# A change to a kernel

A Trainium2 kernel in raw Bass. Each change is traced through the code before it is run; then its result is given, and at the end why.

## The inputs

From the reference program:

~~~python
D_MODEL = 1024
BATCH = 1
SEQ = 256
DEPTH = 1
HEAD_DIM = 64
D_MIX = D_MODEL
GDN_HEADS = (D_MIX // 2) // HEAD_DIM
GDN_WIDTH = GDN_HEADS * HEAD_DIM
SWA_Q_HEADS = (D_MIX - GDN_WIDTH) // HEAD_DIM
SWA_KV_HEADS = 2
SWA_GROUP = SWA_Q_HEADS // SWA_KV_HEADS
SWA_WIDTH = SWA_Q_HEADS * HEAD_DIM
SWA_KV_WIDTH = SWA_KV_HEADS * HEAD_DIM
WINDOW = 128
CONV_WIDTH = 4
CHUNK = 64
D_FF = ((8 * D_MODEL // 3 + 255) // 256) * 256
PROJ_WIDTH = 4 * GDN_WIDTH + 2 * GDN_HEADS + SWA_WIDTH + 2 * SWA_KV_WIDTH
EPS = 1e-6
DEPTH_2 = 2
N_MIXERS = 2
N_HEADS = 16
HEAD_DIM_2 = D_MODEL // N_HEADS
CONV_WIDTH_2 = 3
BRANCHES = ((128, 1), (512, 4), (2048, 16))
NUM_BUCKETS = 32
MAX_DISTANCE = 2048
D_FF_2 = ((8 * D_MODEL // 3 + 255) // 256) * 256
NEG_INF = -1e30
_drawn_inputs = setup_inputs
def setup_inputs(seed=0):
    out = dict(first_inputs(seed))
    for name, value in second_inputs(seed + 1).items():
        if name != "x":
            out[name + "_2"] = value
    return out
def setup_inputs(seed=0):
    import zlib
    import numpy as np
    out = dict(_drawn_inputs(seed))
    spreads = {}
    factors = {'q_norm_w': 3.393, 'k_norm_w': 3.835, 'rel_bias_2': 3.025, 'sinks': 6.881}
    for name, (base, spread) in spreads.items():
        noise = np.random.default_rng([zlib.crc32(name.encode()), seed]).standard_normal(out[name].shape)
        drawn = base * np.exp(spread * noise) if base else spread * noise
        out[name] = __import__('jax').numpy.asarray(drawn.astype(out[name].dtype))
    for name, factor in factors.items():
        out[name] = (out[name] * factor).astype(out[name].dtype)
    return out
~~~

## The kernel

This version passes the check below. Parts that the changes do not touch are left out, as marked.

~~~python
from contextlib import ExitStack
import numpy as np
import concourse.bass as bass
from concourse import mybir
F32, F32R = mybir.dt.float32, mybir.dt.float32r
ALU, ACT, AX = mybir.AluOpType, mybir.ActivationFunctionType, mybir.AxisListType
P = 128
T = 256
TT = T // P
HALF = P // 2
D = 1024
KD = D // P
# ... lines 13 to 54 left out
    at, n = {}, 0
    for w in range(FFN_BASE[0]):
        n += 1
        at[w] = n
# ... lines 59 to 78 left out
    at = {w: w % 3 for w in range(FFN_BASE[0])}
# ... lines 80 to 87 left out
SLOT = slots()
# ... lines 89 to 93 left out
    out, at = {}, 0
# ... lines 95 to 108 left out
class Semaphores:
    def __init__(self, new):
        self.x_lower_loaded = new("x_lower_loaded")
        self.x_upper_loaded = new("x_upper_loaded")
        self.ada_used = new("ada_used")
        self.rows_summed = new("rows_summed")
        self.rows_copied = new("rows_copied")
# ... lines 116 to 122 left out
        self.t5_loaded = new("t5_loaded")
# ... lines 124 to 130 left out
        self.mod_ready = new("mod_ready")
# ... lines 132 to 134 left out
        self.lo_ready = new("lo_ready")
        self.block_used = new("block_used")
# ... lines 137 to 148 left out
        self.y_turned = new("y_turned")
        self.staged_act = new("staged_act")
        self.staged_dve = new("staged_dve")
        self.x_ready = new("x_ready")
        self.squared = new("squared")
        self.sumsq_ready = new("sumsq_ready")
        self.inv_ready = new("inv_ready")
# ... lines 156 to 161 stand in the diff
        self.gab_lo = new("gab_lo")
        self.gab_product = new("gab_product")
        self.gab_copied = new("gab_copied")
        self.gab_ready = new("gab_ready")
        self.gate_exp = new("gate_exp")
        self.gate_dve = new("gate_dve")
        self.gate_done = new("gate_done")
# ... lines 169 to 173 left out
        self.pad_ready = new("pad_ready")
# ... lines 175 to 247 left out
        self.t5_psum = new("t5_psum")
        self.t5_row = new("t5_row")
def build(nc, stream, x_in, consts_in, vectors_in, gab_in, t5_onehot, t5_log, rel_bias, out):
    t5_scratch = nc.dram_tensor("t5_scratch", (16, 384), F32, kind="Internal")
    with ExitStack() as ctx:
        s = Semaphores(lambda name: ctx.enter_context(nc.semaphore(name)))
        ada_landed = [ctx.enter_context(nc.semaphore(f"ada_landed{i}")) for i in range(4)]
        raw_landed = [ctx.enter_context(nc.semaphore(f"raw_landed{i}")) for i in range(RING)]
        def sb(name, shape, dt=F32, stack=ctx):
            return stack.enter_context(nc.sbuf_tensor(name, shape, dt))
# ... lines 258 to 262 left out
        nt = sb("norm_tmp", [P, KD, T])
# ... lines 264 to 269 left out
        mods = sb("mods", [P, 48])
        a1 = sb("a1", [P, 8])
# ... lines 272 to 282 left out
        def normed(n):
            return [h_parts[:, at:at + KD * T].rearrange("p (k t) -> p k t", k=KD) for at in (H_SHIFT[n], H_SHIFT[n] + KD * T)]
        h_hi, h_lo = normed(0)
# ... lines 286 to 291 left out
        ident, tri, future, headsel, ones = (const(n) for n in ("ident", "tri", "future", "headsel", "ones"))
        level_mask = [consts[:, C_AT["levels"][0] + P * i:C_AT["levels"][0] + P * (i + 1)] for i in range(NEXP + 1)]
        with ExitStack() as one:
            def p1(name, shape, dt=F32):
                return sb(name, shape, dt, one)
            kqb = p1("keys_queries", [P, 12, T])
            zT = p1("zT", [P, 4, T])
            kbgT, qdT = (p1(n, [P, 4, P]) for n in ("kbgT", "qdT"))
            kd = p1("kd", [P, 512])
            vb = p1("vb", [P, TT, 512])
            AT, X, qkT, XT = (p1(n, [P, 4, 4 * P]) for n in ("AT", "X_inv", "qkT", "XT"))
            inv_b = p1("inv_b", [P, 4 * 4 * P])
            inv_p = p1("inv_p", [P, 4 * 4 * P])
            qs = p1("qs", [P, 4, T])
            ks = p1("ks", [P, T])
# ... lines 307 to 312 stand in the diff
            gt = p1("gate_tmp", [P, 8, TT * 8])
            beta, g, Gs, coefk, coefq = (p1(n, [P, TT * 8]) for n in ("beta", "g", "Gs", "coefk", "coefq"))
            kds = p1("kds", [P, 2, 8])
            hs = p1("head_stat", [P, 3, TT * 16])
            ss = p1("swa_stat", [P, 3, TT * 10])
            os_ = p1("out_stat", [P, 3, TT * 8])
            rb = p1("rel_bias_sb", [32, 16])
            c_columns = p1("c_columns", [P, 8, 32])
        sc1 = nt[:, 0:6, :].rearrange("p a b -> p (a b)").rearrange("p (h c) -> p h c", h=4)
        eg = pT1[:, :, :].rearrange("p a b -> p (a b)")[:, 0:512].rearrange("p (a b) -> p a b", a=4)
        flat = lambda b: b.rearrange("p a b -> p (a b)")
        mod_rows = [[inv_b[:, 1024 * i + 512 * u:1024 * i + 512 * u + 512] for u in range(2)] for i in range(2)]
        ada_raw = [flat(AT), flat(qkT), flat(X), flat(kqb[:, 0:8, :])]
# ... lines 326 to 328 left out
        oh = XT[0:32, 2, 0:384]
# ... lines 330 to 335 left out
        pad = inv_p[:, 1024:1024 + 2 * 259].rearrange("p (a b) -> p a b", a=2)
# ... lines 337 to 368 left out
        A = [acc[:, 512 * i:512 * (i + 1)] for i in range(4)]
        B = [ctx.enter_context(nc.psum_tensor(f"bank{i}", [P, 512], F32)) for i in range(4, 8)]
        STAT = B[2]
# ... lines 372 to 399 left out
        shift2 = mods[:, 24:32]
# ... lines 401 to 408 left out
        def high_of(w):
            return pieces_of((w_hi, w_hi2), w)
        def low_of(w):
            return pieces_of((w_lo, w_lo2), w)
        def raw_of(r):
            return raw[:, r % RING, :].rearrange("p (k c) -> p k c", k=KD)
        def row_pieces(tiles, w, k, c):
            if SLOT[w] == 2:
                return tiles[0][:, 2, D * k + 512 * c:D * k + 512 * c + 512]
# ... lines 418 to 423 left out
        @block.sync
        def _(sp):
            def load(i):
                if i >= RING:
                    kind, n, _ = LOADS[i - RING]
                    if kind == "w":
                        sp.wait_ge(s.lo_ready, n + 1)
# ... lines 431 to 450 stand in the diff
            for i, (c, t) in enumerate(BY_TOKENS):
                if i < 3:
                    sp.wait_ge(s.staged_act, i + 1)
                else:
                    sp.wait_ge(s.staged_dve, 1)
                sp.dma_start(out[:, 4 * c:4 * c + 4, P * t:P * t + P],
                             stage[:, 4 * c:4 * c + 4, P * t:P * t + P]).then_inc(s.out_stored, 16)
            sp.wait_ge(s.out_stored, 16 * 4)
        @block.gpsimd
        def _(pool):
            pool.memset(c_columns[:, :, :], 0.0).then_inc(s.pool_zeroed, 1)
            pool.memset(zero_r[:, :].bitcast(F32), 0.0).then_inc(s.pool_zeroed, 1)
            pool.memset(pad[:, :, 0:3], 0.0).then_inc(s.pool_zeroed, 1)
# ... lines 464 to 508 left out
        def _(act):
# ... lines 510 to 517 left out
            act.dma_start(oh, t5_onehot).then_inc(s.t5_loaded, 16)
            act.dma_start(rb[:, :], rel_bias).then_inc(s.t5_loaded, 16)
            act.dma_start(t5l, t5_log).then_inc(s.t5_loaded, 16)
            def hi(w):
                r = weight_load(w)
                act.wait_ge(raw_landed[r % RING], (r // RING + 1) * 16)
                if FORMER[w] is not None:
                    act.wait_ge(s.block_used, STEP[FORMER[w]])
                act.activation(high_of(w), raw_of(r), ACT.Copy).then_inc(s.hi_ready, 1)
            def squares(n):
                link(act.activation(root_tmp[:, :], ones, ACT.Sqrt))
                for m in range(KD):
# ... lines 530 to 533 left out
                    act.activation(nt[:, m, :], x[:, m, :], ACT.Square).then_inc(s.squared, 1)
                    if n and m == KD - 3:
                        hi(FFN_BASE[0] + 1)
            def root(n):
                act.wait_ge(s.inv_ready, n + 1)
                act.activation(rms[:, :], inv[:, :], ACT.Sqrt).then_inc(s.rms_ready, 1)
                if n in (2, 4):
                    act.wait_ge(s.rstd_ready, ROWED.index(n) + 1)
                    act.activation(rrow[:, :], B[3][:, 256:512], ACT.Copy).then_inc(s.row_copied, 1)
# ... lines 543 to 552 stand in the diff
            act.activation(c_act[:, :], vecs("c"), ACT.Silu).then_inc(s.c_act, 1)
# ... lines 554 to 577 stand in the diff
                act.activation(dest[w], cacc.rearrange("p (a b) -> p a b", a=2), ACT.Silu).then_inc(s.feature_ready, 1)
                if w < 4:
                    act.wait_ge(s.feature_ready, w + 1)
                    act.activation(head_sq[w].rearrange("p (a b) -> p a b", a=2), dest[w], ACT.Square).then_inc(s.head_squared, 1)
            for w in range(6):
                hi(w + 2)
                act.wait_ge(s.block_used, w + 1)
                if w == 0:
# ... lines 586 to 592 stand in the diff
                    act.wait_ge(s.gab_product, 1)
                    act.activation(gabT, B[0][0:16, 0:T], ACT.Copy).then_inc(s.gab_copied, 1)
                if w == 2:
                    act.wait_ge(s.gate_dve, 1)
                    act.activation(gt[:, 1, :], gt[:, 0, :], ACT.Exp).then_inc(s.gate_exp, 1)
                    act.activation(gt[:, 3, :], gt[:, 2, :], ACT.Exp).then_inc(s.gate_exp, 1)
                    act.activation(gt[:, 4, 0:8], vecs("a_log"), ACT.Exp).then_inc(s.gate_exp, 1)
                    act.wait_ge(s.gate_dve, 2)
                    act.activation(gt[:, 5, :], gt[:, 7, :], ACT.Ln).then_inc(s.gate_exp, 1)
            two = lambda b: b.rearrange("p (a b) -> p a b", a=2)
            def window_queries(w):
                act.wait_ge(s.block_used, w + 1)
                act.activation(qs[:, 2 * (w - 6):2 * (w - 6) + 2, :], two(A[w % 4]), ACT.Copy).then_inc(s.proj_evac, 1)
                act.activation(head_sq[w - 2], A[w % 4], ACT.Square).then_inc(s.head_squared, 1)
            def gates(w):
                act.wait_ge(s.block_used, w + 1)
                act.activation(zT[:, 2 * (w - 9):2 * (w - 9) + 2, :], two(A[w % 4]), ACT.Copy).then_inc(s.proj_evac, 1)
# ... lines 610 to 619 left out
            act.wait_ge(s.block_used, 9)
            act.activation(ks[:, :], A[0][:, 0:256], ACT.Copy).then_inc(s.proj_evac, 1)
            act.activation(swa_vT, A[0][:, 256:512], ACT.Copy).then_inc(s.proj_evac, 1)
# ... lines 623 to 633 left out
            act.activation(vs[:, :, :].rearrange("p t c -> p (t c)"), A[3][:, 0:T], ACT.Copy).then_inc(s.v_ready, 1)
            gates(10)
            def exps(a, sc, hhs=range(4)):
                st = soft_of(a)
                act.wait_ge(s.negmax_ready, 2 * a + hhs[0] // 2 + 1 if a < 2 else a + 3)
                for hh in hhs:
                    for part, (c0, c1) in enumerate(((0, 256), (256, 384))):
                        act.activation(sc[:, hh, c0:c1], sc[:, hh, c0:c1], ACT.Exp,
                                       bias=st[:, 1, 2 * hh + part:2 * hh + part + 1],
# ... lines 643 to 651 left out
            def probs_copy(a, bank, pT):
                if a == 0:
                    act.wait_ge(s.row_scaled, 2)
                for hh in range(4):
                    act.wait_ge(s.ptrans_ready, 4 * a + hh + 1)
                    act.activation(pT[:, hh, :], bank[hh][:, 0:384], ACT.Copy).then_inc(s.ptrans_copied, 1)
            def pv_high(a, bank, dst):
                act.wait_ge(s.pv_ready, a + 1)
                act.activation(dst, bank.rearrange("p (a b) -> p a b", a=2), ACT.Copy).then_inc(s.pv_hi, 1)
            def compact_copy(l, p):
                act.wait_ge(s.xc_ready, 2 * (l - 1) + p + 1)
                act.activation(XC[:, p, :], B[2 + p][:, :], ACT.Copy).then_inc(s.xc_copied, 1)
            def below_copy(l, p):
                act.wait_ge(s.p_ready, 2 * (l - 1) + p + 1)
                act.activation(Pm[:, p, :], B[p][:, 0:256], ACT.Copy).then_inc(s.p_copied, 1)
            def corner_copy(p):
                act.wait_ge(s.p_ready, 2 * (NEXP - 1) + p + 1)
                act.activation(Pm6[p], B[p][HALF:P, :], ACT.Copy).then_inc(s.corner_copied, 1)
            def full_copy(n, gi, bank):
                act.wait_ge(s.xf_ready, n)
                act.activation(X[:, gi, :], bank[:, :], ACT.Copy).then_inc(s.xf_copied, 1)
            for gi in range(4):
                act.wait_ge(s.xtr_ready, gi + 1)
                act.activation(X[:, gi, :].rearrange("p (i lo hi) -> p i lo hi", lo=4, hi=32),
                               big(f"tr{gi}")[:, :].rearrange("p (i hi lo) -> p i lo hi", lo=4, hi=32), ACT.Copy).then_inc(s.x_copied, 1)
# ... lines 677 to 704 left out
            act.activation(u0, B[0][:, :], ACT.Copy).then_inc(s.u_copied, 1)
# ... lines 706 to 708 left out
            for par in range(2):
                rows = slice(64 * par, 64 * par + 64)
                act.activation(oT[rows, :, 0:P], B[2 + par][rows, :].rearrange("p (a b) -> p a b", a=4), ACT.Copy).then_inc(s.o_copied, 1)
            act.wait_ge(s.vn_ready, 1)
            act.activation(vn, B[0][:, :], ACT.Copy).then_inc(s.vn_copied, 1)
            act.wait_ge(s.o1_ready, 1)
            for par in range(2):
                rows = slice(64 * par, 64 * par + 64)
                act.activation(oT[rows, :, P:T], B[par][rows, :].rearrange("p (a b) -> p a b", a=4), ACT.Copy).then_inc(s.o_copied, 1)
# ... lines 718 to 721 left out
            for i in range(2):
                act.wait_ge(s.o_gated, i + 1)
                act.activation(h_hi[:, 2 * i:2 * i + 2, :], oT[:, 2 * i:2 * i + 2, :], ACT.Copy).then_inc(s.o_hi_done, 1)
            hi(14)
            hi(15)
            def silu(f, j, t):
                act.wait_ge(s.block_used, STEP[f, j, t])
# ... lines 729 to 732 left out
            def hid_high(f, j):
                act.wait_ge(s.ht_ready, JF * f + j + 1)
                act.activation(hid_parts(j)[0].rearrange("p a b -> p (a b)"), B[2][:, :], ACT.Copy).then_inc(s.hid_hi_ready, 1)
            def spread(f, half):
                act.wait_ge(s.bc_ready, f + half + 1)
                act.activation(along[:, 512 * half:512 * half + 512], B[3][:, :], ACT.Copy).then_inc(s.bc_copied, 1)
# ... lines 739 to 744 left out
            def turn(n):
                link(act.activation(root_tmp[:, :], ones, ACT.Sqrt))
                for k in range(KD):
                    act.wait_ge(s.x_turned, 4 * (n - 2) + k // 2 + 1)
                    act.activation(normed(n)[0][:, k, :], turned(n, k), ACT.Identity, scale=norm_scale[n][:, k:k + 1]).then_inc(s.h_hi_ready, 1)
# ... lines 750 to 754 left out
            def ffn(f, following):
# ... lines 756 to 761 left out
                for j in range(JF):
# ... lines 763 to 770 left out
                    if f + j == 0:
                        act.wait_ge(s.h_lo_ready, 8 * 2)
                        for i, (c, t) in enumerate(BY_FEATURES):
                            act.wait_ge(s.xt_psum, i + 1)
                            act.activation(xt[:, t, 512 * c:512 * c + 512], A[2 * c + t], ACT.Copy).then_inc(s.xt_copied, 1)
# ... lines 776 to 790 left out
            for i in range(4):
# ... lines 792 to 798 left out
                act.activation(o_hi[:, 2 * i:2 * i + 2, :], yb, ACT.Copy).then_inc(s.by_hi, 1)
# ... lines 800 to 804 left out
            for i in range(5):
# ... lines 806 to 812 left out
                if i < 4:
                    hi(w + 5)
                    hi(w + 6)
                    act.wait_ge(s.block_used, STEP[w + 2])
                    for t in range(TT):
                        act.activation(v2[:, i % 2, t, :], A[2][:, 256 * t:256 * t + 256], ACT.Copy, scale=rms[:, t:t + 1]).then_inc(s.v_scaled, 1)
# ... lines 819 to 831 left out
            for i, (c, t) in enumerate(BY_TOKENS[0:3]):
                act.wait_ge(s.y_turned, i + 1)
                act.activation(stage[:, 4 * c:4 * c + 4, P * t:P * t + P], Bs[(2, 3, 0)[i]].rearrange("p (k c) -> p k c", k=4),
                               ACT.Copy).then_inc(s.staged_act, 1)
        @block.vector
        def _(dve):
# ... lines 838 to 842 left out
            def lo(w):
                dve.wait_ge(s.hi_ready, w)
                dve.tensor_tensor(low_of(w), raw_of(weight_load(w)), high_of(w), ALU.subtract).then_inc(s.lo_ready, 1)
            def accumulate(m):
# ... lines 847 to 853 left out
                if part < 2:
# ... lines 855 to 858 left out
                    else:
                        dve.scalar_tensor_tensor(out=new, in0=raw[:, r % RING, :], scalar=c_act[:, k:k + 1],
                                                 in1=old, op0=ALU.mult, op1=ALU.add).then_inc(s.mod_accumulated, 1)
# ... lines 862 to 865 left out
                else:
                    link(dve.scalar_tensor_tensor(out=mod_acc, in0=lower, scalar=c_act[:, 2 * k:2 * k + 1],
                                                  in1=mod_acc, op0=ALU.mult, op1=ALU.add))
                dve.scalar_tensor_tensor(out=mod_acc, in0=upper, scalar=c_act[:, 2 * k + 1:2 * k + 2],
                                         in1=mod_acc, op0=ALU.mult, op1=ALU.add).then_inc(s.mod_accumulated, 1)
            def modulation(part):
# ... lines 872 to 875 left out
                ins = dve.tensor_tensor(mods[:, m0:m0 + n], mod_bank[part][:, 480:480 + n], vec[:, b0:b0 + n], ALU.add)
                if part % 2 == 0:
                    link(ins)
                    ins = dve.scalar_tensor_tensor(out=a2[:, :], in0=mods[:, 32:40], scalar=1.0, in1=vecs("norm2"),
                                                   op0=ALU.add, op1=ALU.mult)
                ins.then_inc(s.mod_ready, 1)
            def inverse_mean(n):
                dve.wait_ge(s.sumsq_ready, n + 1)
                link(dve.tensor_scalar(ms[:, :], B[3][:, 0:TT], 1.0 / D, EPS, ALU.mult, ALU.add))
# ... lines 885 to 904 stand in the diff
                rstd = B[3][:, 256:512]
                def scaled(k):
                    dve.scalar_tensor_tensor(out=nt[:, k, :], in0=x[:, k, :], scalar=a2[:, k:k + 1],
                                             in1=rstd, op0=ALU.mult, op1=ALU.mult).then_inc(s.t_ready, 1)
                def low(k):
                    dve.wait_ge(s.h_hi_ready, 8 + k + 1)
                    dve.scalar_tensor_tensor(out=normed(1)[1][:, k, :], in0=nt[:, k, :], scalar=shift2[:, k:k + 1],
                                             in1=normed(1)[0][:, k, :], op0=ALU.add, op1=ALU.subtract).then_inc(s.h_lo_ready, 1)
# ... lines 913 to 917 left out
            def residual(last):
                for m in range(KD):
                    if m < KD - 2:
                        dve.wait_ge(s.acc_tile_done, m // 2 + 1)
                    else:
                        dve.wait_ge(s.block_used, last + 1)
                    if m == 0:
                        dve.wait_ge(s.mod_ready, 5)
                    dve.scalar_tensor_tensor(out=x[:, m, :], in0=acc[:, 256 * m:256 * m + 256], scalar=gate1[:, m:m + 1], in1=x[:, m, :],
                                             op0=ALU.mult, op1=ALU.add).then_inc(s.x_ready, 1)
# ... lines 928 to 932 left out
            link(dve.tensor_scalar(b_scale[:, :], vecs("b_ada")[:, 8:16], 1.0, None, ALU.add))
            inverse_mean(0)
            dve.wait_ge(s.rstd_ready, 1)
            for k in range(KD):
                dve.tensor_tensor(nt[:, k, :], x[:, k, :], B[3][:, 256:512], ALU.mult).then_inc(s.x_scaled, 1)
            def first_lows(quarters):
                r = weight_load(0)
                for q in quarters:
                    part = slice(2 * q, 2 * q + 2)
# ... lines 942 to 966 stand in the diff
                    dve.wait_ge(s.cum_ready, 1)
                    link(dve.tensor_copy(Gs[:, :], STAT[:, 32:48]))
                    dve.tensor_tensor(kds[:, 0, :], STAT[:, 48:56], Gs[:, 0:8], ALU.subtract).then_inc(s.decay_dve, 1)
                lo(w + 2)
                if w < 6:
                    dve.wait_ge(s.pad_ready, w + 1)
                    if w:
                        dve.wait_ge(s.feature_ready, w)
                    tile0 = (4, 6, 0, 2, 8, 10)[w]
                    for mt in range(2):
                        o = cacc[:, 256 * mt:256 * mt + 256]
                        cw = V_AT["conv_w"][0] + 4 * (tile0 + mt)
                        dve.tensor_scalar(o, pad[:, mt, 0:256], vec[:, cw:cw + 1], None, ALU.mult).then_inc(s.dve_step, 1)
                        steps[0] += 1
                    for tap in range(1, 4):
                        for mt in range(2):
                            o = cacc[:, 256 * mt:256 * mt + 256]
                            cw = V_AT["conv_w"][0] + 4 * (tile0 + mt) + tap
# ... lines 985 to 1002 left out
                if w == 2:
                    dve.wait_ge(s.t5_psum, 1)
                    dve.wait_ge(s.t5_loaded, 48)
                    dve.tensor_tensor(t5r[:, :], B[1][0:16, 0:384], t5l, ALU.add).then_inc(s.t5_row, 1)
                    dve.wait_ge(s.gate_exp, 3)
                    dve.tensor_scalar(gt[:, 7, :], gt[:, 3, :], 1.0, None, ALU.add).then_inc(s.gate_dve, 1)
# ... lines 1009 to 1023 left out
            two = lambda b: b[:, :].rearrange("p (a b) -> p a b", a=2)
# ... lines 1025 to 1063 left out
            def decay(gi):
# ... lines 1065 to 1070 left out
                dve.tensor_tensor(four(DT[:, gi, :]), four(DT[:, gi, :]), future.unsqueeze(1).broadcast_to([P, 4, P]),
                                  ALU.add).then_inc(s.d_shifted, 1)
# ... lines 1073 to 1095 left out
            for gi in range(4):
                dve.wait_ge(s.x_masked, gi + 1)
                dve.tensor_tensor(four(XT[:, gi, :]), ident.unsqueeze(1).broadcast_to([P, 4, P]), four(XT[:, gi, :]),
                                  ALU.subtract).then_inc(s.xt_ready, 1)
# ... lines 1100 to 1139 left out
            def pv_low(a, bank, dst, high):
                dve.wait_ge(s.pv_hi, a + 1)
                dve.tensor_tensor(dst, bank.rearrange("p (a b) -> p a b", a=2), high, ALU.subtract).then_inc(s.pv_lo, 1)
            softmax_max(0, A, sc1, range(2))
            for l in range(1, NEXP):
                now, then = X_of[l], X_of[l + 1]
                for p in range(2):
                    dve.wait_ge(s.qt_ready, 2 * (l - 1) + p + 1)
                    for par, q in enumerate((B[p][:, 256:512], B[2 + p][:, 0:256])):
                        old, new = blocks_of_parity(now, p, par), blocks_of_parity(then, p, par)
                        if now is then:
                            dve.tensor_tensor(new[:, :, 0:HALF], old[:, :, 0:HALF], q.rearrange("p (q c) -> p q c", q=4),
                                              ALU.subtract).then_inc(s.x_updated, 1)
# ... lines 1153 to 1201 left out
            for i in range(2):
                dve.wait_ge(s.o_hi_done, i + 1)
                dve.tensor_tensor(h_lo[:, 2 * i:2 * i + 2, :], oT[:, 2 * i:2 * i + 2, :], h_hi[:, 2 * i:2 * i + 2, :],
                                  ALU.subtract).then_inc(s.o_lo_done, 1)
# ... lines 1206 to 1213 left out
            def add_piece(r, i, c, t, last):
                if i < 3:
                    dve.wait_ge(s.acc_tile_done, 3 * r + i + 1)
                else:
                    dve.wait_ge(s.block_used, STEP[last])
                piece = xt[:, t, 512 * c:512 * c + 512]
                bank = acc_of[r][2 * c + t]
                if r == 1:
# ... lines 1222 to 1225 left out
                    dve.tensor_tensor(piece, hid, piece, ALU.add).then_inc(s.xt_done, 1)
                else:
                    dve.tensor_tensor(piece, bank, piece, ALU.add).then_inc(s.xt_done, 1)
            def turn(n, last):
                def low(k):
                    dve.wait_ge(s.h_hi_ready, 8 * n + 2 * (k // 2) + 2)
                    high, low = normed(n)
                    dve.scalar_tensor_tensor(out=low[:, k, :], in0=turned(n, k), scalar=norm_scale[n][:, k:k + 1],
                                             in1=high[:, k, :], op0=ALU.mult, op1=ALU.subtract).then_inc(s.h_lo_ready, 1)
# ... lines 1235 to 1255 left out
            def hid_low(f, j):
                high, low = hid_parts(j)
                dve.wait_ge(s.hid_hi_ready, JF * f + j + 1)
                dve.tensor_tensor(low.rearrange("p a b -> p (a b)"), B[2][:, :], high.rearrange("p a b -> p (a b)"),
                                  ALU.subtract).then_inc(s.hid_lo_ready, 1)
# ... lines 1261 to 1293 left out
            for i in range(4):
# ... lines 1295 to 1301 left out
                dve.wait_ge(s.block_used, STEP[w + 1])
                link(dve.tensor_tensor(two(c_sb), two(conv_banks[i % 2][1]), both(rrow2[:, :]), ALU.mult))
                lo(w + 5)
                dve.wait_ge(s.block_used, STEP[w + 2])
                cu_in = cu[:, :, 2:T + 2]
                dve.tensor_tensor(cu_in, two(c_sb), two(conv_banks[i % 2][2]), ALU.mult).then_inc(s.cu_ready, 1)
# ... lines 1308 to 1322 left out
                dve.tensor_tensor(o_lo[:, 2 * i:2 * i + 2, :], yb, o_hi[:, 2 * i:2 * i + 2, :], ALU.subtract).then_inc(s.by_lo, 1)
# ... lines 1324 to 1330 left out
            for i in range(5):
# ... lines 1332 to 1334 left out
                if i < 4:
# ... lines 1336 to 1341 left out
                    dve.wait_ge(s.block_used, STEP[w])
# ... lines 1343 to 1349 left out
                if i < 4:
                    dve.wait_ge(s.block_used, STEP[w + 1])
                    dve.tensor_tensor(k2[:, i % 2, :, :], two(A[1]), both(rrow[:, :]), ALU.mult).then_inc(s.qk_scaled, 1)
# ... lines 1353 to 1381 left out
        def _(pe):
            def mm(o, l, r, start, stop):
                return pe.matmul(o, l, r, start=start, stop=stop, skip_group_check=True)
            def by_halves(o, l, r, start, stop):
                for par in range(2):
                    half = slice(HALF * par, HALF * par + HALF)
                    ins = mm(o[half, :], l[:, half], r, start, stop)
                return ins
            def three(o, wh, wl, xh, xl, first, last):
# ... lines 1391 to 1415 stand in the diff
                wl = low_of(w)
                order = [(k, mt) for k in range(KD) for mt in range(2)] if n is not None else \
                    [(k, mt) for mt in range(2) for k in range(KD)]
                for k, mt in order:
                    if n is not None and mt == 0:
                        if k == 2 and after_two is not None:
                            after_two()
                        pe.wait_ge(s.h_lo_ready, 8 * n + k + 1)
                    if halfway is not None and mt == 1 and k == 0:
                        halfway()
                    c = slice(P * mt, P * mt + P)
                    ins = three(bank[:, 256 * mt:256 * mt + 256], wh[:, k, c], wl[:, k, c], h_hi[:, k, :], h_lo[:, k, :],
                                k == 0 and mt == 0, k == KD - 1)
                ins.then_inc(s.block_used, 1)
            def row_block(w, oh_, ol_, k0, first=False, n=None, tiles=range(KD)):
                pe.wait_ge(s.lo_ready, w + 1)
                wh, wl = high_of(w), low_of(w)
                for m in tiles:
                    c = slice(P * (m % 2), P * (m % 2) + P)
# ... lines 1435 to 1442 left out
                if tiles[-1] == KD - 1:
                    ins.then_inc(s.block_used, 1)
            def token_rows(w, oh_, ol_, k0, banks, order=BY_FEATURES, first=False, r=None, halfway=None, before_last=None):
                pe.wait_ge(s.lo_ready, w + 1)
                for i, (c, t) in enumerate(order):
# ... lines 1448 to 1452 left out
                    bank = banks[2 * c + t] if SLOT[w] == 2 else banks[2 * c + t].rearrange("p (a b) -> p a b", a=2)
                    for k in range(2):
                        oh, ol = oh_[:, k0 + k, tok], ol_[:, k0 + k, tok]
                        wh, wl = row_pieces((w_hi, w_hi2), w, k, c), row_pieces((w_lo, w_lo2), w, k, c)
# ... lines 1457 to 1461 left out
                ins.then_inc(s.block_used, 1)
            def turn(n, half):
                pe.wait_ge(s.xt_done, 4 * (n - 2) + 2 * half + 2)
                for k in range(4 * half, 4 * half + 4):
# ... lines 1466 to 1469 left out
            def square_sums(n, m):
                pe.wait_ge(s.squared, 8 * n + m + 1)
                for t in range(TT):
                    ins = by_halves(B[3][:, t:t + 1], nt[:, m, P * t:P * t + P], ones, m == 0 and t == 0, m == KD - 1)
                return ins
            def sums(n, m0=0):
                for m in range(m0, KD):
                    ins = square_sums(n, m)
                ins.then_inc(s.sumsq_ready, 1)
            def rstd(n):
                pe.wait_ge(s.rms_ready, n + 1)
                for t in range(TT):
# ... lines 1482 to 1502 stand in the diff
                    mm(A[3], zero_r[:, 0:P], zero_r[:, :], True, True)
# ... lines 1504 to 1527 stand in the diff
                    ins = by_halves(mod_bank[part][:, 480 + j:481 + j], mod_accs[part][:, P * j:P * j + P], ones, True, True)
                if columns[-1] == (15, 15, 7, 7)[part]:
                    ins.then_inc(s.mod_summed, 1)
            def head_sums(src, tiles, col, width):
                for t in range(TT):
                    for i in range(tiles):
                        o = STAT[:, col + t * width + 2 * i:col + t * width + 2 * i + 2]
                        ins = by_halves(o, src(i, t), headsel, True, True)
                return ins
            def wait_bank(w):
                v = w - 4
                if 0 <= v < 6:
                    pe.wait_ge(s.pad_ready, v + 1)
                elif v >= 6:
# ... lines 1542 to 1562 stand in the diff
                    ins.then_inc(s.gab_ready, 1)
                if w == 4:
                    pe.wait_ge(s.masks_loaded, 16)
                    pe.wait_ge(s.gate_done, 1)
                    for t in range(TT):
                        mm(STAT[:, 32 + 8 * t:40 + 8 * t], tri, g[:, 8 * t:8 * t + 8], True, True)
                    mm(STAT[:, 48:56], ones.broadcast_to([P, P]), g[:, 0:8], True, True).then_inc(s.cum_ready, 1)
# ... lines 1570 to 1666 left out
            def scores(a, bank, q, k):
                for b in range(2):
# ... lines 1669 to 1673 left out
                    for own in (True, False):
                        for hh in (2 * b, 2 * b + 1):
# ... lines 1676 to 1678 left out
                            else:
                                mm(bank[hh][:, 256:384], q(b)[r, 0:P], k(b)[r, 0:P], True, True).then_inc(s.scores_ready, 1)
# ... lines 1681 to 1862 left out
            def gate_up(f, j, t, after_two=None):
                w, n = gate_block(f, j), 2 * f + 1
                wh, wl = pair_of((w_hi, w_hi2), w), pair_of((w_lo, w_lo2), w)
# ... lines 1866 to 1870 left out
                tok, bank = slice(P * t, P * t + P), two(B[t])
# ... lines 1872 to 1947 left out
            for i in range(5):
# ... lines 1949 to 1952 left out
                if i < 4:
# ... lines 1954 to 1958 left out
                    wh = high_of(w + 2)
                    wl = low_of(w + 2)
# ... lines 1961 to 2011 left out
def lay_out(v):
# ... lines 2013 to 2019 left out
    w_in, w_out, ada = v["w_in"][0], v["w_out"][0], v["w_ada"][0]
# ... lines 2021 to 2042 left out
    stream = []
# ... lines 2044 to 2048 left out
        k, at = n - MOD_START[part], MOD_COLS[part]
# ... lines 2050 to 2090 left out
~~~

## The check

Each version is built for the chip and then run in the instruction-level simulator with its race detector on. The run must end, and the outputs must be finite and agree with the reference within bounds. A version can fail by a data race, a semaphore race, a deadlock, NaN or inf, wrong values, a read of memory that it has not written, or a refusal by the build. The simulator fills memory that was never written with NaN and refuses most reads of bytes that still belong to an earlier tile.

## Change 1, to the kernel above

~~~diff
--- before.py
+++ after.py
@@ -156,6 +156,13 @@
         self.rms_ready = new("rms_ready")
         self.rstd_ready = new("rstd_ready")
         self.t_ready = new("t_ready")
+        self.plain_hi = new("plain_hi")
+        self.plain_lo = new("plain_lo")
+        self.plain_used = new("plain_used")
+        self.shift_hi = new("shift_hi")
+        self.shift_lo = new("shift_lo")
+        self.shift_summed = new("shift_summed")
+        self.bias_ready = new("bias_ready")
         self.h_hi_ready = new("h_hi_ready")
         self.h_lo_ready = new("h_lo_ready")
         self.gab_hi = new("gab_hi")
@@ -307,6 +314,8 @@
             vs = p1("vs", [P, TT, P])
             pT1 = p1("probsT1", [P, 4, 384])
             second_ident = p1("second_ident", [P, HALF])
+            shift_parts = p1("shift_parts", [P, KD, 2], F32R)
+            first_bias = p1("first_bias", [P, 4])
             gab_w = p1("gab_w", [P, KD * 16])
             gab_wh = p1("gab_wh", [P, KD * 16], F32R)
             gab_wl = p1("gab_wl", [P, KD * 16], F32R)
@@ -431,20 +440,22 @@
                     else:
                         sp.wait_ge(s.mod_accumulated, n - MOD_START[1] + 1)
                 sp.dma_start(raw[:, i % RING, :], stream[LOADS[i][2]]).then_inc(raw_landed[i % RING], 16)
-            def load_ada(half, i):
-                if half:
-                    sp.wait_ge(s.ada_used, i + 1)
-                k, c = 4 * (i % 2), 512 * half + (D if i < 2 else 0)
-                sp.dma_start(ada_raw[i].rearrange("p (k c) -> p k c", k=4),
-                             stream[k:k + 4, :, c:c + 512].rearrange("k p c -> p k c")).then_inc(ada_landed[i], 16)
+            def load_ada(i):
+                if i >= 4:
+                    sp.wait_ge(s.ada_used, i - 3)
+                k, c = 4 * (i % 2), 512 * (i // 2 % 2) + (D if i < 4 else 0)
+                sp.dma_start(ada_raw[i % 4].rearrange("p (k c) -> p k c", k=4),
+                             stream[k:k + 4, :, c:c + 512].rearrange("k p c -> p k c")).then_inc(ada_landed[i % 4], 16)
             sp.dma_start(x[:, 0:4, :], x_in[:, 0:4, :]).then_inc(s.x_lower_loaded, 16)
             sp.dma_start(x[:, 4:8, :], x_in[:, 4:8, :]).then_inc(s.x_upper_loaded, 16)
-            for i in range(4):
-                load_ada(0, i)
+            load_ada(0)
+            load_ada(1)
             load(0)
+            load_ada(2)
+            load_ada(3)
             load(1)
-            for i in range(4):
-                load_ada(1, i)
+            for i in range(4, 8):
+                load_ada(i)
             sp.wait_ge(ada_landed[2], 32)
             for i in range(2, len(LOADS)):
                 load(i)
@@ -543,10 +554,7 @@
             def h_high(n, ks=range(KD)):
                 for k in ks:
                     act.wait_ge(s.t_ready, 8 * n + k + 1)
-                    if n:
-                        act.activation(normed(n)[0][:, k, :], nt[:, k, :], ACT.Identity, bias=shift2[:, k:k + 1]).then_inc(s.h_hi_ready, 1)
-                    else:
-                        act.activation(normed(n)[0][:, k, :], nt[:, k, :], ACT.Copy).then_inc(s.h_hi_ready, 1)
+                    act.activation(normed(n)[0][:, k, :], nt[:, k, :], ACT.Identity, bias=shift2[:, k:k + 1]).then_inc(s.h_hi_ready, 1)
             act.wait_ge(s.vectors_loaded, 16)
             act.wait_ge(s.pool_zeroed, 1)
             act.activation(c_columns[:, :, 0], vecs("c"), ACT.Silu).then_inc(s.c_act, 1)
@@ -554,24 +562,34 @@
             act.wait_ge(s.consts_loaded, 16)
             squares(0)
             root(0)
-            def mod_rows_copy(half, u):
-                act.wait_ge(s.ada_used, 4 * half + 2 * u + 2)
-                act.activation(mod_rows[half][u], B[u][:, :], ACT.Copy).then_inc(s.rows_copied, 1)
-            mod_rows_copy(0, 0)
+            def mod_rows_copy(q):
+                act.wait_ge(s.ada_used, 2 * q + 2)
+                act.activation(mod_rows[q // 2][q % 2], B[q % 2][:, :], ACT.Copy).then_inc(s.rows_copied, 1)
+            def plain_high(ks):
+                for k in ks:
+                    act.wait_ge(s.t_ready, k + 1)
+                    act.activation(h_hi[:, k, :], nt[:, k, :], ACT.Copy).then_inc(s.plain_hi, 1)
+            mod_rows_copy(0)
             r = weight_load(0)
             act.wait_ge(raw_landed[r % RING], (r // RING + 1) * 16)
             for q in range(4):
                 act.activation(high_of(0)[:, 2 * q:2 * q + 2, :], raw_of(r)[:, 2 * q:2 * q + 2, :], ACT.Copy).then_inc(s.first_hi, 1)
-                if q == 1:
-                    mod_rows_copy(0, 1)
+            plain_high(range(4))
+            mod_rows_copy(1)
             hi(1)
-            h_high(0, range(4))
+            plain_high(range(4, KD))
             act.dma_start(consts[:, N_FIRST:], consts_in[:, N_FIRST:]).then_inc(s.masks_loaded, 16)
             act.wait_ge(s.gab_loaded, 16)
             act.activation(gab_wh[:, :], gab_w[:, :], ACT.Copy).then_inc(s.gab_hi, 1)
-            mod_rows_copy(1, 0)
-            mod_rows_copy(1, 1)
-            h_high(0, range(4, KD))
+            mod_rows_copy(2)
+            act.wait_ge(s.mod_ready, 3)
+            act.activation(shift_parts[:, 0:4, 0], mods[:, 0:4], ACT.Copy).then_inc(s.shift_hi, 1)
+            mod_rows_copy(3)
+            act.wait_ge(s.mod_ready, 4)
+            act.activation(shift_parts[:, 4:8, 0], mods[:, 4:8], ACT.Copy).then_inc(s.shift_hi, 1)
+            act.wait_ge(s.plain_used, 1)
+            for k in range(KD):
+                act.activation(h_hi[:, k, :], nt[:, k, :], ACT.Identity, bias=mods[:, k:k + 1]).then_inc(s.h_hi_ready, 1)
             dest = [kT[:, 0:2, :], kT[:, 2:4, :], qT[:, 0:2, :], qT[:, 2:4, :], vT[:, 0:2, :], vT[:, 2:4, :]]
             def feature(w):
                 act.wait_ge(s.conv_done, w + 1)
@@ -586,7 +604,14 @@
                     act.wait_ge(s.pool_zeroed, 3)
                 if w:
                     act.wait_ge(s.conv_done, w)
-                act.activation(pad[:, :, 3:259], A[w % 4].rearrange("p (a b) -> p a b", a=2), ACT.Copy).then_inc(s.pad_ready, 1)
+                if w < 2:
+                    act.wait_ge(s.bias_ready, 1)
+                    for mt in range(2):
+                        ins = act.activation(pad[:, mt, 3:259], A[w][:, 256 * mt:256 * mt + 256], ACT.Identity,
+                                             bias=first_bias[:, 2 * w + mt:2 * w + mt + 1])
+                    ins.then_inc(s.pad_ready, 1)
+                else:
+                    act.activation(pad[:, :, 3:259], A[w % 4].rearrange("p (a b) -> p a b", a=2), ACT.Copy).then_inc(s.pad_ready, 1)
                 if w:
                     feature(w - 1)
                 if w == 0:
@@ -885,20 +910,26 @@
                 dve.reciprocal(inv[:, :], ms[:, :]).then_inc(s.inv_ready, 1)
             def first_scaled(k):
                 dve.wait_ge(s.x_scaled, k + 1)
-                dve.tensor_scalar(nt[:, k, :], nt[:, k, :], a1[:, k:k + 1], mods[:, k:k + 1], ALU.mult, ALU.add).then_inc(s.t_ready, 1)
+                dve.wait_ge(s.mod_ready, k // 4 + 1)
+                dve.tensor_scalar(nt[:, k, :], nt[:, k, :], a1[:, k:k + 1], None, ALU.mult).then_inc(s.t_ready, 1)
+            def plain_low(k):
+                dve.wait_ge(s.plain_hi, k + 1)
+                dve.tensor_tensor(h_lo[:, k, :], nt[:, k, :], h_hi[:, k, :], ALU.subtract).then_inc(s.plain_lo, 1)
             def first_low(k):
                 dve.wait_ge(s.h_hi_ready, k + 1)
-                dve.tensor_tensor(h_lo[:, k, :], nt[:, k, :], h_hi[:, k, :], ALU.subtract).then_inc(s.h_lo_ready, 1)
+                dve.scalar_tensor_tensor(out=h_lo[:, k, :], in0=nt[:, k, :], scalar=mods[:, k:k + 1],
+                                         in1=h_hi[:, k, :], op0=ALU.add, op1=ALU.subtract).then_inc(s.h_lo_ready, 1)
             def first_scales(half):
-                c, at = slice(4 * half, 4 * half + 4), 480 + 8 * half
-                dve.wait_ge(s.rows_summed, 2 * half + 1)
+                c, at = slice(4 * half, 4 * half + 4), 480 + 4 * half
+                dve.wait_ge(s.rows_summed, half + 1)
                 link(dve.tensor_tensor(a1[:, c], STAT[:, at:at + 4], b_scale[:, c], ALU.add))
                 dve.tensor_tensor(a1[:, c], a1[:, c], vecs("norm1")[:, c], ALU.mult).then_inc(s.mod_ready, 1)
             def first_shifts(half):
-                c, at = slice(4 * half, 4 * half + 4), 484 + 8 * half
-                dve.wait_ge(s.rows_summed, 2 * half + 2)
+                c, at = slice(4 * half, 4 * half + 4), 488 + 4 * half
+                dve.wait_ge(s.rows_summed, half + 3)
                 dve.tensor_tensor(mods[:, c], STAT[:, at:at + 4], vecs("b_ada")[:, c], ALU.add).then_inc(s.mod_ready, 1)
-                dve.wait_ge(s.mod_ready, 2 * half + 2)
+                dve.wait_ge(s.shift_hi, half + 1)
+                dve.tensor_tensor(shift_parts[:, c, 1], mods[:, c], shift_parts[:, c, 0], ALU.subtract).then_inc(s.shift_lo, 1)
             def h_parts_2():
                 dve.wait_ge(s.rstd_ready, 2)
                 dve.wait_ge(s.mod_ready, 6)
@@ -942,25 +973,30 @@
                     dve.wait_ge(s.first_hi, q + 1)
                     dve.tensor_tensor(low_of(0)[:, part, :], raw_of(r)[:, part, :], high_of(0)[:, part, :],
                                       ALU.subtract).then_inc(s.first_lo if q < 3 else s.lo_ready, 1)
+            first_lows((0, 1))
             first_scales(0)
-            first_lows((0, 1))
-            first_shifts(0)
             for k in range(4):
                 first_scaled(k)
                 if k:
-                    first_low(k - 1)
-            first_low(3)
+                    plain_low(k - 1)
+            plain_low(3)
             first_lows((2, 3))
+            first_scales(1)
+            for k in range(4, KD):
+                first_scaled(k)
+                if k > 4:
+                    plain_low(k - 1)
+            plain_low(KD - 1)
             lo(1)
             dve.wait_ge(s.gab_hi, 1)
             dve.tensor_tensor(gab_wl[:, :], gab_w[:, :], gab_wh[:, :], ALU.subtract).then_inc(s.gab_lo, 1)
-            first_scales(1)
+            first_shifts(0)
             first_shifts(1)
-            for k in range(4, KD):
-                first_scaled(k)
-                if k > 4:
-                    first_low(k - 1)
-            first_low(KD - 1)
+            dve.wait_ge(s.plain_used, 1)
+            for k in range(KD):
+                first_low(k)
+            dve.wait_ge(s.shift_summed, 1)
+            dve.tensor_reduce(first_bias[:, :], A[3][:, 0:8].rearrange("p (n two) -> p n two", two=2), AX.X, ALU.add).then_inc(s.bias_ready, 1)
             for w in range(6):
                 if w == 5:
                     dve.wait_ge(s.masks_loaded, 16)
@@ -1391,25 +1427,31 @@
                 mm(o, wh, xh, first, False)
                 mm(o, wh, xl, False, False)
                 return mm(o, wl, xh, False, last)
-            def column_half(w, bank, ks, after_one=None):
-                if w or ks[0]:
-                    pe.wait_ge(s.lo_ready, w + 1)
+            def column_half(w, bank, ks):
                 wh = high_of(w)
                 wl = low_of(w)
+                if w:
+                    pe.wait_ge(s.lo_ready, w + 1)
                 for k in ks:
-                    if k == 1 and after_one is not None:
-                        after_one()
                     if w == 0 and k in (0, 2, 4):
                         pe.wait_ge(s.first_lo, k // 2 + 1)
                     elif w == 0 and k == 6:
                         pe.wait_ge(s.lo_ready, 1)
-                    pe.wait_ge(s.h_lo_ready, k + 1)
+                    pe.wait_ge(s.plain_lo, k + 1)
                     for mt in range(2):
                         c = slice(P * mt, P * mt + P)
                         ins = three(bank[:, 256 * mt:256 * mt + 256], wh[:, k, c], wl[:, k, c], h_hi[:, k, :], h_lo[:, k, :],
                                     k == 0 and mt == 0, k == KD - 1)
-                if ks[-1] == KD - 1:
-                    ins.then_inc(s.block_used, 1)
+                return ins
+            def shift_products(w, ks):
+                wh, wl = high_of(w), low_of(w)
+                pe.wait_ge(s.shift_lo, ks[-1] // 4 + 1)
+                for k in ks:
+                    for mt in range(2):
+                        c, o = slice(P * mt, P * mt + P), A[3][:, 4 * w + 2 * mt:4 * w + 2 * mt + 2]
+                        mm(o, wh[:, k, c], shift_parts[:, k, :], w + k + mt == 0, False)
+                        ins = mm(o, wl[:, k, c], shift_parts[:, k, :], False, k == KD - 1)
+                return ins
             def column_block(w, bank, n=None, halfway=None, after_two=None):
                 pe.wait_ge(s.lo_ready, w + 1)
                 wh = high_of(w)
@@ -1482,21 +1524,21 @@
                     ins = mm(B[3][:, 256 + P * t:256 + P * t + P], rms[:, t:t + 1].broadcast_to([P, P]), ident, True, True)
                 ins.then_inc(s.rstd_ready, 1)
             two = lambda b: b[:, :].rearrange("p (a b) -> p a b", a=2)
-            def ada(half, i):
-                pe.wait_ge(ada_landed[i], 16 * (half + 1))
-                if half and i % 2 == 0:
-                    pe.wait_ge(s.rows_copied, 1 + i // 2)
+            def ada(i):
+                pe.wait_ge(ada_landed[i % 4], 16 * (i // 4 + 1))
+                if i >= 4 and i % 2 == 0:
+                    pe.wait_ge(s.rows_copied, i // 2 - 1)
                 for k in range(4):
-                    ins = mm(B[i // 2][32 * k:32 * k + 32, :], c_columns[:, 4 * (i % 2) + k, :],
-                             ada_raw[i][:, 512 * k:512 * k + 512], i % 2 == 0, i % 2 == 1)
+                    ins = mm(B[i // 2 % 2][32 * k:32 * k + 32, :], c_columns[:, 4 * (i % 2) + k, :],
+                             ada_raw[i % 4][:, 512 * k:512 * k + 512], i % 2 == 0, i % 2 == 1)
                 ins.then_inc(s.ada_used, 1)
-            def row_sums(half, u):
-                pe.wait_ge(s.rows_copied, 2 * half + u + 1)
-                if half + u:
-                    pe.wait_ge(s.mod_ready, 2 * half + u)
+            def row_sums(q):
+                pe.wait_ge(s.rows_copied, q + 1)
+                if q:
+                    pe.wait_ge(s.mod_ready, q)
                 for j in range(4):
-                    at = 480 + 8 * half + 4 * u + j
-                    ins = mm(STAT[:, at:at + 1], mod_rows[half][u][:, P * j:P * j + P], ones, True, True)
+                    at = 480 + 4 * q + j
+                    ins = by_halves(STAT[:, at:at + 1], mod_rows[q // 2][q % 2][:, P * j:P * j + P], ones, True, True)
                 ins.then_inc(s.rows_summed, 1)
             def warm(n):
                 for _ in range(n):
@@ -1504,24 +1546,32 @@
             pe.wait_ge(s.consts_loaded, 16)
             pe.wait_ge(s.c_act, 1)
             pe.wait_ge(s.pool_zeroed, 2)
-            ada(0, 0)
+            ada(0)
             sums(0)
-            ada(0, 1)
+            ada(1)
             rstd(0)
-            ada(0, 2)
             pe.wait_ge(s.x_scaled, 1)
-            row_sums(0, 0)
-            ada(0, 3)
-            warm(4)
-            row_sums(0, 1)
+            row_sums(0)
             warm(6)
             column_half(0, A[0], range(4))
-            ada(1, 0)
-            ada(1, 1)
-            ada(1, 2)
-            row_sums(1, 0)
-            ada(1, 3)
-            column_half(1, A[1], range(4), lambda: row_sums(1, 1))
+            ada(2)
+            ada(3)
+            warm(2)
+            row_sums(1)
+            warm(6)
+            column_half(0, A[0], range(4, KD))
+            ada(4)
+            column_half(1, A[1], range(4))
+            ada(5)
+            row_sums(2)
+            column_half(1, A[1], range(4, KD)).then_inc(s.plain_used, 1)
+            ada(6)
+            shift_products(0, range(4))
+            ada(7)
+            shift_products(1, range(4))
+            row_sums(3)
+            shift_products(0, range(4, KD)).then_inc(s.block_used, 1)
+            shift_products(1, range(4, KD)).then_inc(s.block_used, 1)
             def modulation(part, columns=range(16)):
                 pe.wait_ge(s.mod_accumulated, MOD_START[part + 1] - MOD_START[1])
                 for j in columns:
@@ -1542,21 +1592,18 @@
                     pe.wait_ge(s.proj_evac, v - 5)
             def project(w, halfway=None):
                 wait_bank(w)
-                if w < 2:
-                    column_half(w, A[w], range(4, KD))
-                else:
-                    column_block(w, A[w % 4], halfway=halfway)
-            for w in range(6):
+                column_block(w, A[w % 4], halfway=halfway)
+            pe.wait_ge(s.gab_lo, 1)
+            for k in range(KD):
+                pe.wait_ge(s.h_lo_ready, k + 1)
+                a, b = gab_wh[:, 16 * k:16 * k + 16], gab_wl[:, 16 * k:16 * k + 16]
+                ins = three(B[0][0:16, 0:T], a, b, h_hi[:, k, :], h_lo[:, k, :], k == 0, k == KD - 1)
+            ins.then_inc(s.gab_product, 1)
+            pe.wait_ge(s.t5_loaded, 48)
+            mm(B[1][0:16, 0:384], rb[:, :], oh, True, True).then_inc(s.t5_psum, 1)
+            for w in range(2, 6):
                 project(w)
-                if w == 0:
-                    pe.wait_ge(s.gab_lo, 1)
-                    for k in range(KD):
-                        a, b = gab_wh[:, 16 * k:16 * k + 16], gab_wl[:, 16 * k:16 * k + 16]
-                        ins = three(B[0][0:16, 0:T], a, b, h_hi[:, k, :], h_lo[:, k, :], k == 0, k == KD - 1)
-                    ins.then_inc(s.gab_product, 1)
-                    pe.wait_ge(s.t5_loaded, 48)
-                    mm(B[1][0:16, 0:384], rb[:, :], oh, True, True).then_inc(s.t5_psum, 1)
-                if w == 1:
+                if w == 2:
                     pe.wait_ge(s.gab_copied, 1)
                     for t in range(TT):
                         ins = pe.transpose(STAT[:, 16 * t:16 * t + 16], gabT[:, P * t:P * t + P], ident[0:16, 0:16])
~~~

### Trace

1. The hunks in order.
   - Semaphores: seven new names, `plain_hi`, `plain_lo`, `plain_used`, `shift_hi`, `shift_lo`, `shift_summed`, `bias_ready`.
   - SBUF: `shift_parts` [P,8,2] F32R and `first_bias` [P,4], 64 + 16 bytes per partition.
   - Sync queue: `load_ada(i)` for i 0..7, interleaved with `load(0)` and `load(1)`.
   - ACT: `h_high` loses its n=0 branch. `plain_high`, `mod_rows_copy(q)`, two shift copies and biased `h_hi` writes come in. The pad copy for w<2 takes `first_bias`.
   - DVE: `first_scaled` only multiplies. `plain_low`, the new `first_low`, reordered scales and shifts, and a `tensor_reduce` of A[3] follow.
   - PE: `column_half` changes, `shift_products` writes A[3], `ada` and `row_sums` are renumbered, the prologue is reordered, the gab product moves before the loop, and the loop becomes `range(2, 6)`.

2. Do the weight loads of the modulation still hand over their buffers? `load_ada(4)` waits `ada_used` ≥ 1, which is `ada(0)`, the reader of `ada_raw[0]`. `load_ada(7)` waits ≥ 4, which is `ada(3)`. PE `ada(4)` waits `ada_landed[0]` ≥ 32. `ada(4)` reuses B[0] after `rows_copied` ≥ 1, and `ada(6)` reuses B[1] after ≥ 2. The middle trip `ada(5)` continues the B[0] group with start False. This closes on those counts.

3. Can PE write STAT (B[2]) while DVE reads it? `row_sums(q)` waits `mod_ready` ≥ q. The DVE order is scales(0) = 1, scales(1) = 2, shifts(0) = 3, shifts(1) = 4. Columns are 480, 484, 488 and 492 for q = 0..3, and the readers use `480 + 4 * half` and `488 + 4 * half`, with `rows_summed` 1, 2, 3, 4. Each read precedes the next write. `by_halves` writes the two 64-row halves of one column, so no partition is left out.

4. Does the `h_hi`/`h_lo` double use race? The plain values are written by ACT (`plain_hi`) and DVE (`plain_lo`), and read by PE up to `column_half(1, A[1], range(4, KD)).then_inc(s.plain_used, 1)`. PE matmuls complete in program order by the Trainium skill's TensorE page, so that increment covers the earlier column halves. ACT and DVE both wait `plain_used` ≥ 1 before overwriting. DVE's plain reads of `h_hi` precede `plain_lo`, which PE awaited before `plain_used`. ACT reads `mods` after `mod_ready` ≥ 4. The overwrite is ordered.

5. Are the A[3] groups sound? `warm` ends before `column_half(0, A[0], range(4, KD))`, and no warm call follows in the printed prologue. The first shift product has w+k+mt = 0 and starts. Its output spans 128 partitions, so by the Trainium skill's PSUM page `first_mm` clears the bank's bits on all four quadrants. The other columns, 2..7, then overwrite on first touch and accumulate afterwards. For w=1, k=0, mt=1 the start flag is False and the column is 6. The high and low parts of the shift land in adjacent columns, which the reduce over `two` adds. The arithmetic is `W @ shift`, added as the bias to the plain product.

6. Are `shift_parts` written before PE reads them? ACT writes column 0 of k 0..3 with `shift_hi` 1 after `mod_ready` 3. DVE waits `shift_hi` ≥ 1, writes column 1 and raises `shift_lo` to 1. `shift_products(·, range(4))` waits `ks[-1] // 4 + 1` = 1, and the upper half waits 2. All 16 columns have a writer first.

7. Does the prologue itself move forward?
   - ACT passes `mod_rows_copy(0)` at `ada_used` 2, does `first_hi` 1..4, then waits `t_ready`.
   - DVE finishes `first_lows((0, 1))` and `first_scales(0)` at `rows_summed` 1, and scales k 0..3.
   - PE then does half 0, `ada(2)`, `ada(3)`; ACT copies row 1; `row_sums(1)` leads to `first_scales(1)` and k 4..7.
   - `hi(1)`, `lo(1)` and `gab_lo` precede `first_shifts(0)`, which needs `rows_summed` 3, from PE after `ada(5)`.
   - `mod_rows_copy(3)` needs `ada_used` 8. PE reaches `ada(7)` after `shift_lo` 1, which needs only `shift_hi` 1, issued before that copy.
   - `row_sums(3)` then gives `mod_ready` 4 and `shift_lo` 2.

   No cycle appears up to the two last shift products.

8. What do those last products signal? The lines are `shift_products(0, range(4, KD)).then_inc(s.block_used, 1)` and `shift_products(1, range(4, KD)).then_inc(s.block_used, 1)`. `block_used` becomes 2, which serves the w=0 and w=1 evacuations of ACT. The tail of DVE's prologue is `dve.wait_ge(s.shift_summed, 1)`, before the `tensor_reduce` that increments `bias_ready`. Who raises `shift_summed`?

9. The name is new in this diff, so an untouched, omitted line cannot use it. Among the added lines it occurs twice: the creation `self.shift_summed = new("shift_summed")` and that wait. The added increments are to `plain_hi`, `plain_lo`, `plain_used`, `shift_hi`, `shift_lo`, `bias_ready` and the older names. The value stays 0, and the wait asks for 1.

10. Who hangs with it? DVE has done `first_low` for k 0..7, so PE completes the gab product and, once the t5 loads land, `t5_psum`. PE then enters `column_block(2)`, which waits `lo_ready` ≥ 3. Only lo(0) and lo(1) are done, and lo(2) lies in DVE's later loop. ACT at w=0 does hi(2), passes `block_used` ≥ 1, and waits `bias_ready` ≥ 1, which DVE never raises. All three engines stop.

11. Could something else fail before that? B[0] for gab follows row copy 2, awaited by `row_sums(2)`. B[1] follows copy 3, awaited by `row_sums(3)`. `nt` is not written after `first_scaled` in the prologue, so its readers do not collide. The sizes added are 80 bytes per partition. The DVE reduce has one PSUM input and an F32 output. The ACT identity with a [P,1] bias has the operand form already used in `h_high`. No earlier fault is found.

12. Forecast: the unsignalled `shift_summed` stops DVE on every schedule, and ACT and PE stop behind it. No possible race found ranks above it, so the run is expected not to end.

Verdict before the run: it deadlocks (chance of passing: 2 in 100).

### Result

The version deadlocked.

~~~text
DeadlockException: Deadlock detected!
simulate(): machine quiescent with 53 timeline(s) still parked — deadlock:
  core 0 I-1863: parked on SemWait { wait: SyncWait { sync_type: semaphore, id: 153, ant_name: Some("shift_summed"), wait_mode: sem_ge_imm, wait_value: Some(1), wait_reg: None }, receive_overhead_ns: 7 }
  core 0 I-3720: parked on SemWait { wait: SyncWait { sync_type: semaphore, id: 124, ant_name: Some("lo_ready"), wait_mode: sem_ge_imm, wait_value: Some(3), wait_reg: None }, receive_overhead_ns: 29 }
[cut]
~~~

## Trying a fix

Steps 8 to 10 found it: I-1863 is the wait for `shift_summed` 1, which nothing raises; I-3720 is the wait for `lo_ready` 3 behind it. The rest is cut. A repair must order the reduce after the last product, which `block_used` 2 already marks.

~~~diff
--- before.py
+++ after.py
@@ -162,5 +162,4 @@
         self.shift_hi = new("shift_hi")
         self.shift_lo = new("shift_lo")
-        self.shift_summed = new("shift_summed")
         self.bias_ready = new("bias_ready")
         self.h_hi_ready = new("h_hi_ready")
@@ -996,5 +995,5 @@
             for k in range(KD):
                 first_low(k)
-            dve.wait_ge(s.shift_summed, 1)
+            dve.wait_ge(s.block_used, 2)
             dve.tensor_reduce(first_bias[:, :], A[3][:, 0:8].rearrange("p (n two) -> p n two", two=2), AX.X, ALU.add).then_inc(s.bias_ready, 1)
             for w in range(6):
~~~

`block_used` reaches 2 only with the last matmul into A[3], so the reduce runs and `bias_ready` frees ACT. `column_block(3)` overwrites A[3] only after `lo_ready` 4, which follows the reduce through `bias_ready` and `hi_ready` 3. The remaining risk is code that the deadlock hid, such as the first of the two biased pad writes, which carries no increment of its own, and left-out users of `gab_ready`. Passing is more likely than not. Chance of passing: 77 in 100.

The patched version passed the check.

The run confirms that the reduce, `bias_ready` and all that follows now complete in the simulator, with values within bounds; the patched version was not run on a chip. The patch cures the fault: `block_used` 2 comes with the last product into A[3], so no order beyond the needed one is added. It gives up only a separate semaphore. The biased pad writes that the forecast doubted raised no race here.

## Why change 1 failed

The rule is from the code: a wait needs an increment that reaches its value. Before the change there was no such reduce and no semaphore for it; the shift was added on DVE in `first_scaled`. A chip would hang as well, since its engine waits on the same semaphore (not run); the Trainium skill's page on debugging hangs lists unsatisfiable semaphore waits as a cause.

The trace in hindsight. The forecast was right. Step 9 decided it, and step 10 named the wait on PE that the message confirms. Step 9's claim about the left-out lines rests on the name being absent before this diff, and the result bears it out. The patched version differs only in this semaphore, and its pass shows no second fault of the change in the simulator; that settles nothing for a chip. ACT's stop at `bias_ready` stays likely, since the message is cut.

To carry over. When a change adds semaphores, pair every new wait with the increment that reaches its value, and check which semaphore the producing instruction really signals; here the products raised `block_used` while DVE waited on `shift_summed`.
